# A change to a kernel

A Trainium2 kernel in Tile. Each change is traced through the code before it is run; then its result is given, and at the end why.

## The inputs

From the reference program:

~~~python
D_MODEL = 2048
BATCH = 1
SEQ = 512
DEPTH = 1
CHUNK = 64
LEFT_CHUNKS = 8
BAND = LEFT_CHUNKS + 1
N_HEADS = 16
HEAD_DIM = 64
ATTN_WIDTH = N_HEADS * HEAD_DIM
MAX_REL = 128
POOL_WINDOWS = (2, 4, 8, 16)
N_POOL_GROUPS = len(POOL_WINDOWS)
POOL_WIDTH = D_MODEL // 2
POOL_GROUP = POOL_WIDTH // N_POOL_GROUPS
IN_WIDTH = 3 * ATTN_WIDTH + POOL_WIDTH + 2 * D_MODEL
D_FF = ((8 * D_MODEL + 3 * 256 - 1) // (3 * 256)) * 256
EPS = 1e-6
NEG_INF = -1e30
kernel_name = "hybrid_chunk_attn_pool_gated_block"
_drawn_inputs = setup_inputs
def setup_inputs(seed: int = 0) -> dict:
    key = jax.random.key(seed)
    ks = jax.random.split(key, 16)
    f32 = jnp.float32
    def nrm(k, shape, fan_in):
        return jax.random.normal(k, shape, f32) * (fan_in ** -0.5)
    def gain(k, shape):
        return 1.0 + 0.02 * jax.random.normal(k, shape, f32)
    return {
        "x": jax.random.normal(ks[0], (BATCH, SEQ, D_MODEL), f32),
        "norm_mix": gain(ks[1], (DEPTH, D_MODEL)),
        "w_in": nrm(ks[2], (DEPTH, D_MODEL, IN_WIDTH), D_MODEL),
        "rel_bias": 0.1 * jax.random.normal(ks[3], (DEPTH, N_HEADS, 2 * MAX_REL + 1), f32),
        "pool_w": nrm(ks[4], (DEPTH, N_POOL_GROUPS, POOL_GROUP, POOL_GROUP), POOL_GROUP),
        "pool_scale": gain(ks[5], (DEPTH, POOL_WIDTH)),
        "w_branch_a": nrm(ks[6], (DEPTH, ATTN_WIDTH, D_MODEL), ATTN_WIDTH),
        "w_branch_b": nrm(ks[7], (DEPTH, POOL_WIDTH, D_MODEL), POOL_WIDTH),
        "w_out": nrm(ks[8], (DEPTH, D_MODEL, D_MODEL), D_MODEL),
        "norm_ffn": gain(ks[9], (DEPTH, D_MODEL)),
        "w_gate_up": nrm(ks[10], (DEPTH, D_MODEL, 2 * D_FF), D_MODEL),
        "w_down": nrm(ks[11], (DEPTH, D_FF, D_MODEL), D_FF),
        "norm_final": gain(ks[12], (D_MODEL,)),
    }
def setup_inputs(seed=0):
    import zlib
    import numpy as np
    out = dict(_drawn_inputs(seed))
    spreads = {}
    factors = {'norm_mix': 5.199,
     'rel_bias': 8.0,
     'pool_scale': 5.705,
     'norm_ffn': 14.193,
     'norm_final': 8.448}
    for name, (base, spread) in spreads.items():
        noise = np.random.default_rng([zlib.crc32(name.encode()), seed]).standard_normal(out[name].shape)
        drawn = base * np.exp(spread * noise) if base else spread * noise
        out[name] = __import__('jax').numpy.asarray(drawn.astype(out[name].dtype))
    for name, factor in factors.items():
        out[name] = (out[name] * factor).astype(out[name].dtype)
    return out
~~~

## The kernel

This version passes the check below. Parts that the changes do not touch are left out, as marked.

~~~python
import math
from collections import deque
from contextlib import ExitStack
import concourse.bass as bass
import concourse.tile as tile
from concourse import mybir
from concourse._compat import with_exitstack
from concourse.masks import make_identity
F32 = mybir.dt.float32
F32R = mybir.dt.float32r
AF = mybir.ActivationFunctionType
ALU = mybir.AluOpType
AX = mybir.AxisListType
P = 128
EPS = 1e-6
# ... lines 16 to 32 stand in the diff
    tc: tile.TileContext,
    x: bass.AP,
    norm_mix: bass.AP,
    w_in: bass.AP,
    rel_bias: bass.AP,
    pool_w: bass.AP,
    pool_scale: bass.AP,
    w_branch_a: bass.AP,
    w_branch_b: bass.AP,
    w_out: bass.AP,
    norm_ffn: bass.AP,
    w_gate_up: bass.AP,
    w_down: bass.AP,
    norm_final: bass.AP,
    out: bass.AP,
):
    nc = tc.nc
    _, S, D = x.shape
    NT = S // P
    KD = D // P
    H = rel_bias.shape[1]
    AW = w_branch_a.shape[1]
    DH = AW // H
    KA = AW // P
    PWID = w_branch_b.shape[1]
# ... lines 58 to 72 stand in the diff
        serial[0] += 1
        if pool is not None:
            return pool.tile([P, 512], dt, tag="b", name=f"{name}_{serial[0]}")
        return slots.tile([P, 512], dt, tag="t", name=f"{name}_{serial[0]}")
    def bank(kind):
        serial[0] += 1
        return psum.tile([P, 512], F32, tag=kind, name=f"ps{kind}_{serial[0]}", bufs=3 if kind == "d" else 5)
    mm = nc.tensor.matmul
    units = []
    def rows(w, r0, nk, c0, ncol):
        return w[r0:r0 + nk * P, c0:c0 + ncol].rearrange("(k p) c -> p k c", p=P)
    def add_panel(w, nk, c0, r0=0, cuts=None):
        k = 0
        for n in cuts or [KU] * (nk // KU):
            units.append((rows(w, r0 + k * P, n, c0, CU), n))
            k += n
# ... lines 89 to 117 stand in the diff
        i = state["use"]
        state["use"] += 1
        ready = i + (SPLIT if i >= len(FIRST_CUTS) else 2)
        hi_to(ready)
        if i < len(FIRST_CUTS):
            lo_to(ready)
# ... lines 124 to 130 stand in the diff
    def step():
        now, later[:] = list(later), []
        for fn in now:
            fn()
        since[0] += 1
        if waiting and since[0] >= spacing[0]:
            active.append(waiting.popleft())
            since[0] = 0
        for g in list(active):
            if next(g, "end") == "end":
                active.remove(g)
        for n in behind:
            lo_to(n)
            load_to(n + AHEAD)
        behind.clear()
    def drain():
        while active or waiting or later:
            step()
    def product(ps, wh, wl, ah, al, start, stop):
        mm(ps, wl, ah, start=start, stop=False)
        mm(ps, wh, ah, start=False, stop=False)
        mm(ps, wh, al, start=False, stop=stop)
    def panel(nk, ah, al, evac, before=None, kind="d"):
        banks = [bank(kind), bank(kind)]
        k0, half = 0, 0
        while k0 < nk:
            hi, lo, n = next_unit()
            for oc in range(2):
                if before is not None:
                    before(half)
                half += 1
                for k in range(n):
                    kk = k0 + k
                    c = slice(oc * P, (oc + 1) * P)
                    product(banks[oc], hi[:, k, c], lo[:, k, c], ah[kk], al[kk], kk == 0, kk == nk - 1)
                step()
                if k0 + n == nk:
                    evac(oc, banks[oc])
            k0 += n
    def split(src, name, scale=None, pool=None):
        h = slot(F32R, name + "h", pool)
        l = slot(F32R, name + "l", pool)
        if scale is None:
            nc.scalar.activation(h, src, AF.Copy)
            later.append(lambda: nc.vector.tensor_tensor(l, src, h.bitcast(F32), op=ALU.subtract))
        else:
            nc.scalar.activation(h, src, AF.Copy, scale=scale)
            later.append(lambda: nc.vector.scalar_tensor_tensor(
                l, src, scale, h.bitcast(F32), op0=ALU.mult, op1=ALU.subtract))
        return h, l
    def newton(y, a, t):
        nc.vector.tensor_tensor(t, y, y, op=ALU.mult)
        nc.vector.tensor_tensor(t, t, a, op=ALU.mult)
        nc.vector.tensor_scalar(y, y, -0.5, None, op0=ALU.mult)
        nc.vector.scalar_tensor_tensor(y, t, -3.0, y, op0=ALU.add, op1=ALU.mult)
    NB = AW // CU
    for i in range(NB):
        for part in range(3):
            add_panel(w_in, KD, part * AW + i * CU, cuts=FIRST_CUTS if i == part == 0 else None)
    for i in range(PWID // CU):
        add_panel(w_in, KD, 3 * AW + i * CU)
    GA, GB = 3 * AW + PWID, 3 * AW + PWID + D
    n_blk = D // CU
    b_order = [("g", 0), ("g", 1)] + [x for i in range(n_blk) for x in ((("y", i), ("g", i + 2)))]
    b_order = [x for x in b_order if x[1] < n_blk]
    for what, i in b_order:
        if what == "g":
            add_panel(w_in, KD, GB + i * CU)
        else:
            add_panel(w_branch_b, KB, i * CU)
# ... lines 201 to 239 stand in the diff
        if c != 1:
            load_to(min(AHEAD, c or 1))
    ident = const.tile([P, P], F32, name="ident")
    make_identity(nc, ident)
    warm = slot(mybir.dt.bfloat16, "warm")
# ... lines 245 to 252 stand in the diff
    nc.gpsimd.dma_start(rb_sb[:, 0:2 * MAX_REL + 1], rel_bias[0])
    nc.gpsimd.dma_start(grow2[0:KD], norm_ffn.rearrange("o (k p) -> (o k) p", p=P))
    nc.gpsimd.dma_start(grow2[KD:], pool_scale.rearrange("o (k p) -> (o k) p", p=P))
    w_ps = bank("d")
    for _ in range(WARM):
        mm(w_ps, warm[:, :P], warm, start=True, stop=True)
    gains = const.tile([P, 2 * KD + KB], F32, name="gains")
# ... lines 260 to 266 stand in the diff
        j = k * P - x_cols[c][0]
# ... lines 268 to 288 stand in the diff
            nc.vector.tensor_tensor_reduce(out=junk[:, :x_cols[c][1]], in0=xn[c][:, t], in1=xn[c][:, t], scale=1.0,
                                           scalar=0.0, op0=ALU.mult, op1=ALU.add, accum_out=ssq[:, t, c:c + 1])
            if t % 2:
                yield
    def row_rstd(ss, y, a, tmp):
        nc.vector.tensor_reduce(a, ss, axis=AX.X, op=ALU.add)
        nc.vector.tensor_scalar(a, a, 1.0 / D, EPS, op0=ALU.mult, op1=ALU.add)
        nc.scalar.activation(y, a, AF.Sqrt)
        nc.vector.reciprocal(y, y)
        newton(y, a, tmp)
    def first_norm(then):
        yield
        yield
        for c in range(len(x_cols)):
            yield from squares(c)
        row_rstd(ssq, rstd, small[:, 0], small[:, 1])
        yield
        ps = bank("a")
# ... lines 307 to 309 left out
        ps = bank("a")
# ... lines 311 to 315 left out
    last = 2 * MAX_REL
# ... lines 317 to 321 left out
    def evac_q(pair, ps):
        tmp = slot(F32, "qf")
# ... lines 324 to 327 left out
        def rest():
            nc.vector.tensor_tensor(qa[HIHALF], tmp[LOHALF], qa.bitcast(F32)[LOHALF], op=ALU.subtract)
            nc.vector.tensor_tensor(qb[LOHALF], tmp[HIHALF], qb.bitcast(F32)[HIHALF], op=ALU.subtract)
        later.append(rest)
        Q[2 * pair], Q[2 * pair + 1] = qa, qb
    def evac_k(pair, ps):
        tmp = slot(F32, "kf")
        nc.vector.tensor_tensor(tmp, ps, r_bc, op=ALU.mult)
        ka, kb, kl = slot(F32R, "ka"), slot(F32R, "kb"), slot(F32R, "kl")
# ... lines 337 to 340 left out
        def rest():
            nc.vector.tensor_tensor(kl[LOHALF], tmp[LOHALF], ka.bitcast(F32)[LOHALF], op=ALU.subtract)
            nc.vector.tensor_tensor(kl[HIHALF], tmp[HIHALF], kb.bitcast(F32)[HIHALF], op=ALU.subtract)
# ... lines 344 to 346 left out
    def panel_v(i, pool):
        banks = [bank("d"), bank("d")]
        k0 = 0
        while k0 < KD:
            hi, lo, n = next_unit()
            for b in range(2):
                for k in range(n):
                    kk = k0 + k
                    for t in (2 * b, 2 * b + 1):
                        o = banks[b][:, (t % 2) * CU:(t % 2 + 1) * CU]
                        tok = slice(t * P, (t + 1) * P)
                        first = kk == 0 and t % 2 == 0
                        final = kk == KD - 1
# ... lines 360 to 379 left out
    def attention(h):
        i, pair, odd = h // (CU // DH), h // 2, h % 2
        hh = h % (CU // DH)
# ... lines 383 to 385 left out
        nc.sync.dma_start(bias, bass.AP(tensor=rb_dram.tensor, offset=rb_dram.offset + h * BW + 1,
                                        ap=[[1, P], [1, 512]]))
# ... lines 388 to 390 left out
        ps = {}
        def scores(t):
# ... lines 393 to 397 left out
            tok = slice(t * P, (t + 1) * P)
# ... lines 399 to 467 left out
        done = 0
# ... lines 469 to 483 left out
    def turn_ahead(half):
        for k in X_TURNS.get(half, ()):
            turn_x(k)
    q0 = []
    def q0_evac():
        for m in range(2):
            evac_q(m, q0[m])
            yield
    midpool = ctx.enter_context(ExitStack())
    mid = None
    turn_x(0)
    lo_to(1)
    turn_x(1)
    norm_gen = first_norm(q0_evac)
    active.append(norm_gen)
# ... lines 499 to 505 stand in the diff
            xpool.close()
            mid = midpool.enter_context(tc.tile_pool(name="mid", bufs=N_SLOTS_B, reuse_waits="tile"))
        else:
            panel(KD, XH, XL, lambda oc, ps, i=i: evac_q(2 * i + oc, ps))
            panel(KD, XH, XL, lambda oc, ps, i=i: evac_k(2 * i + oc, ps))
        panel_v(i, mid)
        for h in range(CU // DH):
            waiting.append(attention(i * (CU // DH) + h))
    U = {}
# ... lines 515 to 521 stand in the diff
    YBH, YBL = {}, {}
    def pooling(g):
        w = WINDOWS[g]
        pw = slot(F32, "pw")
        nc.sync.dma_start(pw.rearrange("p (k e) -> p k e", k=2), pool_w[g].rearrange("(k p) e -> p k e", p=P))
        pwh, pwl = split(pw, "pw")
        yield
        dh, dl = [], []
        for j in range(2):
            u = U.pop(2 * g + j)
            prev, sh = u, 1
            while sh < w:
                s = slot(F32, "s")
                nc.vector.tensor_tensor(s[:, sh:], prev[:, sh:], prev[:, :512 - sh], op=ALU.add)
# ... lines 536 to 541 left out
            nc.vector.tensor_tensor(d[:, :w], d[:, :w], u[:, :w], op=ALU.subtract)
            a, b = split(d, "d")
            dh.append(a)
            dl.append(b)
            yield
        yield
        for e in range(2):
            ps = bank("a")
            for k in range(2):
                c = slice(k * 256 + e * P, k * 256 + (e + 1) * P)
                product(ps, pwh[:, c], pwl[:, c], dh[k], dl[k], k == 0, k == 1)
            m = 2 * g + e
            yield
            YBH[m], YBL[m] = split(ps, "yb", gains[:, 2 * KD + m:2 * KD + m + 1], mid)
            yield
# ... lines 557 to 563 stand in the diff
        nc.scalar.activation(SG[m], SG[m], AF.Sigmoid)
    def evac_b(m, ps):
        T[m] = SG.pop(m)
        nc.vector.tensor_tensor(T[m], ps, T[m], op=ALU.mult)
# ... lines 568 to 578 stand in the diff
            if i == 1:
                drain()
        else:
            panel(KB, YBH, YBL, lambda oc, ps, i=i: evac_b(2 * i + oc, ps))
    YAH, YAL = {}, {}
    def split_ya():
        for j in range(KA):
            YAH[j], YAL[j] = split(YA[j], "ya", pool=mid)
            if j % 2:
# ... lines 588 to 740 stand in the diff
def kernel(**inputs):
# ... lines 742 to 748 stand in the diff
        arrays[f"in_{name}"] = a
        args.append(nc.dram_tensor(f"in_{name}", a.shape, mybir.dt.from_np(a.dtype), kind="ExternalInput").ap())
    args.append(nc.dram_tensor("out_0", _OUT, F32, kind="ExternalOutput").ap())
    with tile.TileContext(nc) as tc:
        hybrid_block_kernel(tc, *args)
    r = run_bass_kernel_spmd(nc, [arrays], core_ids=[0])
    return r.results[0]["out_0"]
~~~

## The check

Each version is built for the chip and then run in the instruction-level simulator with its race detector on. The run must end, and the outputs must be finite and agree with the reference within bounds. A version can fail by a data race, a semaphore race, a deadlock, NaN or inf, wrong values, a read of memory that it has not written, or a refusal by the build. The simulator fills memory that was never written with NaN and refuses most reads of bytes that still belong to an earlier tile. Tile gives a tile its slot at its first write; tiles of one tag take their slots in the order in which the code first writes them, while other ready work may be reordered; a deadlock over slots is found when the kernel is built. The race detector takes semaphore waits and drains, with what follows from them, as order. Queue order serves between TensorE's matmuls and transposes, except in the row-tile case below; on another engine it does not order a compute instruction's write after an earlier compute instruction's read, whatever the distance. It also counts as data races, when nothing orders them, two engines on one PSUM bank and 32-partition quadrant, reads included; two matmuls from different row tiles of one tiling mode into one bank and quadrant; and two Pool instructions in which different Q7 cores both read or both write the same 16 partitions, the cores being counted from each operand's start partition. A wait on an engine's compute instruction covers its earlier compute instructions. Most reads of SBUF or PSUM bytes last written under another tensor's name are refused, padding included.

## Change 1, to the kernel above

~~~diff
--- before.py
+++ after.py
@@ -16,17 +16,21 @@
 NEG_INF = -1e30
 MAX_REL = 128
 WINDOWS = (2, 4, 8, 16)
-N_SLOTS = 64
+N_SLOTS = 31
 N_SLOTS_B = 16
 KU = 4
 CU = 256
 AHEAD = 3
 SPLIT = 3
 FIRST_CUTS = (2, 2, 4, 4, 4)
-FF_BLOCKS = (12, 12, 10, 10)
-KT_LAST = 4
-M_EARLY = 10
 WARM = 7
+PRODUCTS = ("P1", "P5", "P6", "P3", "P7", "P2", "P4")
+NP = len(PRODUCTS)
+NPAIR = 4
+N_RAW2 = 6
+N_C = 6
+LOAD_AHEAD = 7
+T_BY_DMA = False
 @with_exitstack
 def hybrid_block_kernel(
     ctx: ExitStack,
@@ -58,15 +62,20 @@
     KB = PWID // P
     F = w_down.shape[1]
     KF = F // P
-    assert S == 512 and DH == 64 and sum(FF_BLOCKS) == KF
+    assert S == 512 and DH == 64
     x = x[0]
     w_in, w_out, w_gate_up, w_down = w_in[0], w_out[0], w_gate_up[0], w_down[0]
     w_branch_a, w_branch_b, pool_w = w_branch_a[0], w_branch_b[0], pool_w[0]
     out = out[0]
     const = ctx.enter_context(tc.tile_pool(name="const", bufs=1))
     stage = ctx.enter_context(tc.tile_pool(name="stage", bufs=1))
-    slots = ctx.enter_context(tc.tile_pool(name="slots", bufs=N_SLOTS))
-    psum = ctx.enter_context(tc.tile_pool(name="psum", bufs=1, space=bass.MemoryType.PSUM))
+    early = ctx.enter_context(ExitStack())
+    const1 = early.enter_context(tc.tile_pool(name="const1", bufs=1))
+    slots = early.enter_context(tc.tile_pool(name="slots", bufs=N_SLOTS))
+    xtiles = ctx.enter_context(ExitStack())
+    xhl = xtiles.enter_context(tc.tile_pool(name="xhl", bufs=2 * KD, side="right"))
+    early_ps = ctx.enter_context(ExitStack())
+    psum = early_ps.enter_context(tc.tile_pool(name="psum", bufs=1, space=bass.MemoryType.PSUM))
     ctx.enter_context(tc.manual_schedule())
     serial = [0]
     def slot(dt=F32, name="t", pool=None):
@@ -89,29 +98,32 @@
         assert k == nk
     state = {"load": 0, "hi": 0, "lo": 0, "use": 0}
     raw_t, hi_t, lo_t, behind = {}, {}, {}, []
+    def staged(kind, i, dt=F32R):
+        return stage.tile([P, KU * CU], dt, tag=kind, name=f"{kind}{i}", bufs=AHEAD if kind == "raw" else SPLIT)
+    def ku(t, nk):
+        return t[:, :nk * CU].rearrange("p (k c) -> p k c", c=CU)
     def load_to(n):
         while state["load"] < min(n, len(units)):
             i = state["load"]
             ap, nk = units[i]
-            raw_t[i] = stage.tile([P, KU, CU], F32, tag="raw", name=f"raw{i}", bufs=AHEAD)
-            nc.sync.dma_start(raw_t[i][:, :nk], ap)
+            raw_t[i] = staged("raw", i, F32)
+            nc.sync.dma_start(ku(raw_t[i], nk), ap)
             state["load"] += 1
     def hi_to(n):
         while state["hi"] < min(n, len(units)):
             i = state["hi"]
-            nk = units[i][1]
+            m = units[i][1] * CU
             load_to(i + 1)
-            hi_t[i] = stage.tile([P, KU, CU], F32R, tag="hi", name=f"hi{i}", bufs=SPLIT)
-            nc.scalar.activation(hi_t[i][:, :nk], raw_t[i][:, :nk], AF.Copy)
+            hi_t[i] = staged("hi", i)
+            nc.scalar.activation(hi_t[i][:, :m], raw_t[i][:, :m], AF.Copy)
             state["hi"] += 1
     def lo_to(n):
         while state["lo"] < min(n, len(units)):
             i = state["lo"]
-            nk = units[i][1]
+            m = units[i][1] * CU
             hi_to(i + 1)
-            lo_t[i] = stage.tile([P, KU, CU], F32R, tag="lo", name=f"lo{i}", bufs=SPLIT)
-            nc.vector.tensor_tensor(lo_t[i][:, :nk], raw_t[i][:, :nk], hi_t[i][:, :nk].bitcast(F32),
-                                    op=ALU.subtract)
+            lo_t[i] = staged("lo", i)
+            nc.vector.tensor_tensor(lo_t[i][:, :m], raw_t[i][:, :m], hi_t[i].bitcast(F32)[:, :m], op=ALU.subtract)
             del raw_t[i]
             state["lo"] += 1
     def next_unit():
@@ -124,7 +136,8 @@
         else:
             behind.append(ready)
         load_to(ready + AHEAD - 1)
-        return hi_t.pop(i), lo_t.pop(i), units[i][1]
+        nk = units[i][1]
+        return ku(hi_t.pop(i), nk), ku(lo_t.pop(i), nk), nk
     active, waiting, later = [], deque(), []
     since = [99]
     spacing = [6]
@@ -201,39 +214,12 @@
     for i in range(n_blk):
         add_panel(w_in, KD, GA + i * CU)
         add_panel(w_branch_a, KA, i * CU)
-    for i in range(n_blk):
-        add_panel(w_out, KD, i * CU)
-    def cuts_of(n):
-        cuts = []
-        while n:
-            m = KU if n > 2 * KU or n == KU or n == 2 * KU else min(KU, (n + 1) // 2)
-            cuts.append(m)
-            n -= m
-        return cuts
-    ff_order = []
-    starts = [sum(FF_BLOCKS[:b]) for b in range(len(FF_BLOCKS))]
-    for b, n in enumerate(FF_BLOCKS):
-        for f in range(0, n, 2):
-            if b == 0 or f > 0:
-                ff_order.append(("gu", b, f))
-        if b + 1 < len(FF_BLOCKS):
-            ff_order.append(("gu", b + 1, 0))
-        ff_order.append(("down", b, 0))
-    for what, b, f in ff_order:
-        if what == "gu":
-            c = (starts[b] + f) * P
-            add_panel(w_gate_up, KD, c)
-            add_panel(w_gate_up, KD, F + c)
-        else:
-            for i in range(D // CU):
-                n = FF_BLOCKS[b] - (KT_LAST if b == len(FF_BLOCKS) - 1 else 0)
-                add_panel(w_down, n, i * CU, starts[b] * P, cuts_of(n))
     x_cols = [(0, 128), (128, 128), (256, 256), (512, 512), (1024, 512), (1536, 512)]
     xpool = ctx.enter_context(ExitStack())
     xn_pool = xpool.enter_context(tc.tile_pool(name="xn", bufs=1, reuse_waits="tile"))
     xn = [xn_pool.tile([P, NT, n], F32, name=f"xn{c}") for c, (f0, n) in enumerate(x_cols)]
-    grow = const.tile([KD, P], F32, name="grow")
-    grow2 = const.tile([KD + KB, P], F32, name="grow2")
+    grow = const1.tile([KD, P], F32, name="grow")
+    grow2 = const1.tile([KD + KB, P], F32, name="grow2")
     nc.sync.dma_start(grow, norm_mix.rearrange("o (k p) -> (o k) p", p=P))
     for c, (f0, n) in enumerate(x_cols):
         nc.sync.dma_start(xn[c], x[:, f0:f0 + n].rearrange("(t p) f -> p t f", p=P))
@@ -245,8 +231,6 @@
     nc.vector.memset(warm, 0.0)
     ones = slot(F32, "ones")[:, :P]
     nc.vector.memset(ones, 1.0)
-    onesr = const.tile([P, P], F32R, name="onesr")
-    nc.vector.tensor_copy(onesr, ones)
     nc.scalar.activation(ones, ones, AF.Copy)
     BW = 640
     rb_sb = slot(F32, "rb")[:H]
@@ -260,7 +244,6 @@
     g_ps = bank("a")
     nc.tensor.transpose(g_ps[:, :KD], grow, ident[:KD, :KD])
     nc.vector.tensor_copy(gains[:, :KD], g_ps[:, :KD])
-    xt_dram = tc.dram_tile([KD, P, 512], F32, name="xt_dram")
     XH, XL = [None] * KD, [None] * KD
     def turn_x(k):
         c = max(c for c, (f0, n) in enumerate(x_cols) if f0 <= k * P)
@@ -268,21 +251,16 @@
         ps = bank("a")
         for t in range(NT):
             nc.tensor.transpose(ps[:, t * P:(t + 1) * P], xn[c][:, t, j:j + P], ident)
-        XH[k], XL[k], xt = slot(F32R, "xh"), slot(F32R, "xl"), slot(F32, "xt")
+        XH[k], XL[k] = (xhl.tile([P, 512], F32R, tag="x", name=f"x{n}{k}") for n in "hl")
+        xt = slot(F32, "xt")
         g = gains[:, k:k + 1]
         nc.scalar.activation(XH[k], ps, AF.Copy, scale=g)
         nc.scalar.activation(xt, ps, AF.Copy)
         nc.vector.scalar_tensor_tensor(XL[k], xt, g, XH[k].bitcast(F32), op0=ALU.mult, op1=ALU.subtract)
-        spills.append((k, xt))
-    spills = []
-    def spill():
-        for k, xt in spills:
-            nc.sync.dma_start(xt_dram[k], xt)
-            yield
     ssq = const.tile([P, NT, len(x_cols)], F32, name="ssq")
-    junk = const.tile([P, 512], F32, name="junk")
-    rstd = const.tile([P, NT], F32, name="rstd")
-    r_bc = const.tile([P, 512], F32, name="r_bc")
+    junk = const1.tile([P, 512], F32, name="junk")
+    rstd = const1.tile([P, NT], F32, name="rstd")
+    r_bc = const1.tile([P, 512], F32, name="r_bc")
     small = const.tile([P, 2, NT], F32, name="small")
     def squares(c):
         for t in range(NT):
@@ -499,7 +477,6 @@
     for i in range(NB):
         if i == 0:
             panel(KD, XH, XL, lambda oc, ps: q0.append(ps), turn_ahead, "a")
-            active.append(spill())
             panel(KD, XH, XL, lambda oc, ps: evac_k(oc, ps))
             for _ in norm_gen:
                 pass
@@ -515,7 +492,7 @@
     def evac_u(m, ps):
         U[m] = slot(F32, "u", mid)
         nc.vector.tensor_tensor(U[m], ps, r_bc, op=ALU.mult)
-    inv_cnt = const.tile([P, len(WINDOWS), 16], F32, name="inv_cnt")
+    inv_cnt = const1.tile([P, len(WINDOWS), 16], F32, name="inv_cnt")
     for g, w in enumerate(WINDOWS):
         for t in range(w):
             nc.gpsimd.memset(inv_cnt[:, g, t:t + 1], 1.0 / (t + 1))
@@ -557,7 +534,8 @@
     for i in range(PWID // CU):
         panel(KD, XH, XL, lambda oc, ps, i=i: evac_u(2 * i + oc, ps))
         active.append(pooling(i))
-    SG, T, MH, ML = {}, {}, {}, {}
+    SG, T = {}, {}
+    m_dram = {}
     def evac_gate(m, ps):
         SG[m] = slot(F32, "sg")
         nc.vector.tensor_tensor(SG[m], ps, r_bc, op=ALU.mult)
@@ -568,11 +546,9 @@
     def evac_a(m, ps):
         s = SG.pop(m)
         nc.vector.tensor_tensor(s, ps, s, op=ALU.mult)
-        nc.vector.tensor_tensor(T[m], T[m], s, op=ALU.add)
-    def merged(ms):
-        for m in ms:
-            MH[m], ML[m] = split(T.pop(m), "m")
-            yield
+        nc.vector.tensor_tensor(s, T.pop(m), s, op=ALU.add)
+        m_dram[m] = tc.dram_tile([P, 512], F32, name=f"m_dram{m}")
+        nc.gpsimd.dma_start(m_dram[m], s)
     for what, i in b_order:
         if what == "g":
             panel(KD, XH, XL, lambda oc, ps, i=i: evac_gate(2 * i + oc, ps))
@@ -588,153 +564,436 @@
                 yield
     for _ in split_ya():
         step()
+    late = ctx.enter_context(ExitStack())
+    pools = {}
+    righted = ctx.enter_context(ExitStack())
+    def forms_pool(which, side):
+        pools[which] = (righted if side == "right" else late).enter_context(
+            tc.tile_pool(name=f"forms{which}", bufs=1, side=side, reuse_waits="tile"))
+    def new_forms(which):
+        serial[0] += 1
+        return {p: pools[which].tile([P, NPAIR, 2, 256], F32R, tag=f"f{p}", name=f"f{p}_{serial[0]}") for p in PRODUCTS}
+    live = [0]
+    def new_half():
+        while live[0] >= 2:
+            yield
+        live[0] += 1
+        serial[0] += 1
+        return pools["half"].tile([P, 2, 2, 512], F32, tag="h", name=f"half_{serial[0]}", bufs=2)
+    building = [False]
+    def build(forms, h, half):
+        while building[0]:
+            yield
+        building[0] = True
+        yield from build_forms(forms, h, half)
+        live[0] -= 1
+        building[0] = False
+    def build_forms(forms, h, half):
+        prs = slice(2 * h, 2 * h + 2)
+        a11, a12 = half[:, :, 0, 0:256], half[:, :, 1, 0:256]
+        a21, a22 = half[:, :, 0, 256:512], half[:, :, 1, 256:512]
+        serial[0] += 1
+        s = pools["half"].tile([P, 2, 256], F32, tag="s", name=f"s_{serial[0]}", bufs=1)
+        s3 = pools["half"].tile([P, 2, 256], F32, tag="s3", name=f"s3_{serial[0]}", bufs=1)
+        tt = nc.vector.tensor_tensor
+        plan = [("P1", a11, 1, None), ("P5", s, 1, lambda: tt(s, a22, a21, op=ALU.subtract)),
+                ("P6", s, -1, lambda: tt(s, s, a11, op=ALU.add)),
+                ("P3", s, 1, lambda: tt(s, s, a12, op=ALU.subtract)),
+                ("P7", s3, 1, lambda: tt(s3, a11, a21, op=ALU.subtract)), ("P2", a12, 1, None), ("P4", a22, 1, None)]
+        for p, src, sign, make in plan:
+            if make:
+                make()
+            hi, lo = forms[p][:, prs, 0], forms[p][:, prs, 1]
+            nc.scalar.activation(hi, src, AF.Copy, scale=float(sign))
+            yield
+            if sign > 0:
+                tt(lo, src, hi.bitcast(F32), op=ALU.subtract)
+            else:
+                nc.vector.scalar_tensor_tensor(lo, src, -1.0, hi.bitcast(F32), op0=ALU.mult, op1=ALU.subtract)
+    def build_merged(forms, kb):
+        hs = []
+        for h in range(2):
+            half = yield from new_half()
+            for j in range(4):
+                nc.sync.dma_start(half[:, j // 2, j % 2], m_dram[8 * kb + 4 * h + j])
+            hs.append(half)
+            yield
+        for h in range(2):
+            yield from build(forms, h, hs[h])
     for i in range(n_blk):
         panel(KD, XH, XL, lambda oc, ps, i=i: evac_gate(2 * i + oc, ps))
         if i == n_blk - 1:
-            active.append(merged(range(M_EARLY, 2 * i)))
+            XH = XL = None
+            xtiles.close()
+            forms_pool("A", "right")
+            pools["half"] = righted.enter_context(tc.tile_pool(name="half", bufs=2, side="right", reuse_waits="tile"))
+            fo = new_forms("A")
+            active.append(build_merged(fo, 0))
+            spacing[0] = 0
         panel(KA, YAH, YAL, lambda oc, ps, i=i: evac_a(2 * i + oc, ps))
-        if 2 * i < M_EARLY:
-            active.append(merged(range(2 * i, 2 * i + 2)))
-    active.append(merged(range(2 * n_blk - 2, 2 * n_blk)))
-    step()
-    step()
-    step()
-    X1, HH, HL = {}, {}, {}
-    acc = [None]
-    def evac_o(m, ps):
-        xt = slot(F32, "xt", mid)
-        nc.sync.dma_start(xt, xt_dram[m])
-        X1[m] = xt
-        nc.vector.tensor_tensor(xt, ps, xt, op=ALU.add)
-        sq = slot(F32, "sq")
-        nc.scalar.activation(sq, xt, AF.Square)
-        g = gains[:, KD + m:KD + m + 1]
+    drain()
+    midpool.close()
+    early.close()
+    early_ps.close()
+    forms_pool("B", "left")
+    rawp = late.enter_context(tc.tile_pool(name="raw2", bufs=N_RAW2, reuse_waits="tile"))
+    cpools = [late.enter_context(tc.tile_pool(name="c", bufs=N_C, reuse_waits="tile"))]
+    ps2 = late.enter_context(tc.tile_pool(name="psum2", bufs=1, space=bass.MemoryType.PSUM, reuse_waits="tile"))
+    def ctile():
+        serial[0] += 1
+        return cpools[-1].tile([P, 2, 512], F32, tag="c", name=f"c_{serial[0]}")
+    def bank2(kind):
+        serial[0] += 1
+        if kind == "a":
+            return ps2.tile([P, 512], F32, tag="a", name=f"psa_{serial[0]}", bufs=2)
+        return ps2.tile([P, 2, 512], F32, tag=kind, name=f"ps{kind}_{serial[0]}", bufs=2 if kind == "x" else 1)
+    jobs, wunits = [], []
+    class Job:
+        def __init__(self, w, k0, npair, c1, c2, forms, done, acc=None, preload=None):
+            self.w, self.k0, self.npair, self.c, self.forms = w, k0, npair, (c1, c2), forms
+            self.done, self.acc, self.preload = done, acc, preload
+            self.base = len(wunits)
+            self.nh = npair // 2
+            jobs.append(self)
+            for p in PRODUCTS:
+                for h in range(self.nh):
+                    wunits.append((self, p, h))
+            self.raw = {}
+        def quarter(self, s, f, h):
+            r0 = (self.k0 + 4 * h) * P
+            v = self.w[r0:r0 + 4 * P, self.c[f]:self.c[f] + 512]
+            return v.rearrange("(k s p) c -> s p k c", s=2, p=P)[s]
+        def at(self, p, h):
+            return self.base + PRODUCTS.index(p) * self.nh + h
+    loads = []
+    def plan_loads():
+        for j in jobs:
+            for h in range(j.nh):
+                loads.append((j.at("P1", h), j, "11", h))
+                loads.append((j.at("P5", h) - (4 if T_BY_DMA else 0), j, "t1" if T_BY_DMA else "12", h))
+                loads.append((j.at("P6", h), j, "22", h))
+                if T_BY_DMA:
+                    loads.append((j.at("P7", h) - 4, j, "t3", h))
+                loads.append((j.at("P2", h), j, "21", h))
+        loads.sort(key=lambda x: x[0])
+    def rawtile(j, q, h):
+        serial[0] += 1
+        name = f"r{q}_{serial[0]}"
+        if q == ("t1" if T_BY_DMA else "11"):
+            t = stage.tile([P, KU * CU], F32, tag="raw", name=name, bufs=AHEAD)
+        else:
+            t = rawp.tile([P, KU * CU], F32, tag="r", name=name)
+        j.raw[q, h] = t
+        return t
+    def wide(t):
+        return t.rearrange("p (k c) -> p k c", c=512)
+    def load2_to(n):
+        while loads and loads[0][0] <= n:
+            _, j, q, h = loads.pop(0)
+            t = rawtile(j, q, h)
+            s, f = {"11": (0, 0), "12": (0, 1), "21": (1, 0), "22": (1, 1), "t1": (0, 0), "t3": (1, 1)}[q]
+            nc.sync.dma_start(wide(t), j.quarter(s, f, h))
+            if q[0] == "t":
+                nc.gpsimd.dma_start(wide(t), j.quarter(0, 1, h), accum_op=ALU.add)
+    st2 = {"t": 0, "hi": 0, "lo": 0}
+    def source(i):
+        j, p, h = wunits[i]
+        a = ("t1" if T_BY_DMA else "11") if p in ("P5", "P6") else "11"
+        q = {"P1": "11", "P5": a, "P6": a, "P3": "22", "P7": "t3" if T_BY_DMA else "12", "P2": "21", "P4": "21"}[p]
+        return j.raw[q, h]
+    def t_to(n):
+        while st2["t"] < min(n, len(wunits)):
+            i = st2["t"]
+            j, p, h = wunits[i]
+            r = {q: t for (q, hh), t in j.raw.items() if hh == h}
+            run = r.get("t1", r.get("11"))
+            lo2_to(i - j.nh + 1)
+            if p == "P5" and not T_BY_DMA:
+                nc.vector.tensor_tensor(run, run, r["12"], op=ALU.add)
+            elif p == "P6":
+                nc.vector.tensor_tensor(run, run, r["22"], op=ALU.add)
+            elif p == "P7" and not T_BY_DMA:
+                nc.vector.tensor_tensor(r["12"], r["12"], r["22"], op=ALU.add)
+            elif p == "P4":
+                nc.vector.tensor_tensor(r["21"], r["21"], run, op=ALU.add)
+            st2["t"] += 1
+    def hi2_to(n):
+        while st2["hi"] < min(n, len(wunits)):
+            i = st2["hi"]
+            t_to(i + 1)
+            hi_t[-1 - i] = staged("hi", f"w{i}")
+            nc.scalar.activation(hi_t[-1 - i], source(i), AF.Copy)
+            st2["hi"] += 1
+    def lo2_to(n):
+        while st2["lo"] < min(n, len(wunits)):
+            i = st2["lo"]
+            hi2_to(i + 1)
+            lo_t[-1 - i] = staged("lo", f"w{i}")
+            nc.vector.tensor_tensor(lo_t[-1 - i], source(i), hi_t[-1 - i].bitcast(F32), op=ALU.subtract)
+            st2["lo"] += 1
+    TOK = (slice(0, P), slice(P, 2 * P))
+    def run_job(j):
+        forms = j.forms
+        X = Y = Z = None
+        a = p5 = u2 = None
+        for n, p in enumerate(PRODUCTS):
+            if p == "P1":
+                X = ps = bank2("x")
+            elif p == "P5":
+                Y = ps = bank2("y")
+            elif p == "P2":
+                Z = ps = bank2("y")
+            else:
+                ps = Y if p == "P3" else X
+            for h in range(j.nh):
+                i = j.base + n * j.nh + h
+                load2_to(i + LOAD_AHEAD)
+                t_to(i + SPLIT + 1)
+                hi2_to(i + SPLIT)
+                hi, lo = wide(hi_t.pop(-1 - i)), wide(lo_t.pop(-1 - i))
+                for t in range(2):
+                    for k in range(2):
+                        fh, fl = forms[p][:, 2 * h + k, 0, TOK[t]], forms[p][:, 2 * h + k, 1, TOK[t]]
+                        first = p in ("P1", "P5", "P2") and h == 0 and k == 0
+                        last = h == j.nh - 1 and k == 1
+                        mm(ps[:, t], fh, lo[:, k], start=first, stop=False, skip_group_check=True)
+                        mm(ps[:, t], fh, hi[:, k], start=False, stop=False, skip_group_check=True)
+                        mm(ps[:, t], fl, hi[:, k], start=False, stop=last, skip_group_check=True)
+                if h == j.nh - 1:
+                    if p == "P1":
+                        a = ctile()
+                        nc.scalar.activation(a, X, AF.Copy)
+                        if j.acc:
+                            nc.gpsimd.dma_start(a, j.acc["11"], accum_op=ALU.add)
+                    elif p == "P5":
+                        p5 = ctile()
+                        nc.scalar.activation(p5, Y, AF.Copy, scale=-1.0)
+                        if j.acc:
+                            nc.gpsimd.dma_start(p5, j.acc["22"], accum_op=ALU.add)
+                    elif p == "P6":
+                        u2 = ctile()
+                        nc.scalar.activation(u2, X, AF.Copy, scale=-1.0)
+                    elif p == "P3":
+                        nc.vector.tensor_tensor(u2, u2, Y, op=ALU.subtract)
+                        if j.acc:
+                            nc.gpsimd.dma_start(u2, j.acc["12"], accum_op=ALU.add)
+                        j.done("12", u2)
+                    elif p == "P7":
+                        nc.vector.tensor_tensor(p5, p5, X, op=ALU.subtract)
+                        j.done("22", p5)
+                        if j.acc:
+                            c21 = ctile()
+                            nc.sync.dma_start(c21, j.acc["21"])
+                    elif p == "P2":
+                        nc.vector.tensor_tensor(a, a, Z, op=ALU.add)
+                        j.done("11", a)
+                    elif p == "P4":
+                        if j.acc:
+                            nc.vector.tensor_tensor(c21, c21, X, op=ALU.add)
+                        else:
+                            c21 = ctile()
+                            nc.scalar.activation(c21, X, AF.Copy)
+                        j.done("21", c21)
+                step()
+                lo2_to(i + SPLIT)
+    def tok2(ap, th, c0):
+        return ap[th * 256:(th + 1) * 256, c0:c0 + 512].rearrange("(t p) c -> p t c", p=P)
+    BLK = ("11", "12", "21", "22")
+    x1p = {(p, b): tc.dram_tile([P, 2, 512], F32, name=f"x1p{p}{b}") for p in range(2) for b in BLK}
+    x1d = {(p, b): tc.dram_tile([P, 2, 512], F32, name=f"x1d{p}{b}") for p in range(2) for b in BLK}
+    ssq1 = const.tile([P, NT, 4], F32, name="ssq1")
+    sq = const.tile([P, 512], F32, name="sq")
+    r2 = const.tile([P, NT], F32, name="r2")
+    fin = const.tile([P, 2, NT], F32, name="fin")
+    halves = {}
+    def turned(src, th, half, scale):
+        for c2 in range(2):
+            ps = bank2("a")
+            for c in range(2):
+                for t in range(2):
+                    nc.tensor.transpose(ps[:, (2 * c + t) * P:(2 * c + t + 1) * P],
+                                        src[:, t, (2 * c2 + c) * P:(2 * c2 + c + 1) * P], ident)
+            yield
+            o = half[:, c2, :, th * 256:(th + 1) * 256]
+            v = ps.rearrange("p (s n) -> p s n", s=2)
+            if scale is None:
+                nc.scalar.activation(o, v, AF.Copy)
+            else:
+                for s in range(2):
+                    nc.scalar.activation(o[:, s], v[:, s], AF.Copy, scale=scale(2 * c2 + s))
+    def x1_ready(p, b, c):
+        th, fb = int(b[0]) - 1, int(b[1]) - 1
+        nc.gpsimd.dma_start(x1d[p, b], c)
+        yield
+        for t in range(2):
+            nc.scalar.activation(sq, c[:, t], AF.Square,
+                                 accum_out=ssq1[:, 2 * th + t, 2 * p + fb:2 * p + fb + 1])
+            yield
+        if (p, fb) not in halves:
+            halves[p, fb] = None
+            halves[p, fb] = yield from new_half()
+        while halves[p, fb] is None:
+            yield
+        m0 = KD + p * 8 + fb * 4
+        yield from turned(c, th, halves[p, fb], lambda n: gains[:, m0 + n:m0 + n + 1])
+        if th == 1:
+            if p not in gu_forms:
+                gu_forms[p] = new_forms("AB"[p])
+            yield from build(gu_forms[p], fb, halves.pop((p, fb)))
+    def wait_then(n, g):
+        for _ in range(n):
+            yield
+        yield from g
+    def in_turn(*gs):
+        for g in gs:
+            yield from g
+    def o_done(kb, p):
+        ready = set()
+        def done(b, c):
+            if kb == 0:
+                nc.gpsimd.dma_start(x1p[p, b], c)
+                return
+            ready.add(b)
+            active.append(wait_then(4 if b == "12" else 2, x1_ready(p, b, c)))
+        return done
+    gu_forms = {}
+    def second_norm():
+        row_rstd(ssq1, r2, fin[:, 0], fin[:, 1])
+        yield
+    NG = F // 512
+    gp = {(p, b): tc.dram_tile([P, 2, 512], F32, name=f"gp{p}_{b}") for p in range(NG) for b in BLK}
+    hid = {}
+    def hidden(p, th, gate, up):
+        for t in range(2):
+            nc.scalar.activation(gate[:, t], gate[:, t], AF.Silu, scale=r2[:, 2 * th + t:2 * th + t + 1])
+        yield
+        for t in range(2):
+            nc.vector.scalar_tensor_tensor(up[:, t], up[:, t], r2[:, 2 * th + t:2 * th + t + 1], gate[:, t],
+                                           op0=ALU.mult, op1=ALU.mult)
+            yield
+        yield
+        if p not in hid:
+            hid[p] = yield from new_half()
+        yield from turned(up, th, hid[p], None)
+        if th == 1:
+            yield from build_down(p)
+    def g_done(kb, p):
+        got = {}
+        def done(b, c):
+            if kb == 0:
+                nc.gpsimd.dma_start(gp[p, b], c)
+                return
+            got[b] = c
+            if b == "11":
+                active.append(hidden(p, 0, got["11"], got["12"]))
+            elif b == "21":
+                active.append(hidden(p, 1, got["21"], got["22"]))
+        return done
+    d_forms = {}
+    down_run = [0]
+    def build_down(p):
+        b, h = p // 2, p % 2
+        while b < n_down - 1 and down_run[0] < 2 * b:
+            yield
+        if b not in d_forms:
+            d_forms[b] = new_forms("B" if b == n_down - 1 else "A")
+        yield from build(d_forms[b], h, hid.pop(p))
+    n_down = (NG + 1) // 2
+    ssq2 = const.tile([P, NT, 4], F32, name="ssq2")
+    r3 = const.tile([P, 2, NT], F32, name="r3")
+    def d_done(b, p):
+        def done(blk, c):
+            if b < n_down - 1:
+                nc.gpsimd.dma_start(x1d[p, blk], c, accum_op=ALU.add)
+            else:
+                last_done(p, blk, c)
+        return done
+    ys = {}
+    def last_done(p, blk, c):
+        th, fb = int(blk[0]) - 1, int(blk[1]) - 1
+        ys[p, blk] = y = c
         def rest():
-            if acc[0] is None:
-                acc[0] = sq
+            for t in range(2):
+                col = ssq2[:, 2 * th + t, 2 * p + fb:2 * p + fb + 1]
+                nc.scalar.activation(sq, y[:, t], AF.Square, accum_out=col)
+                f0 = p * 1024 + fb * 512
+                nc.gpsimd.tensor_tensor(y[:, t], y[:, t], gf[:, f0:f0 + 512], op=ALU.mult)
+                yield
+        if p == 1 and blk in ("11", "21"):
+            active.append(in_turn(rest(), store(th)))
+        else:
+            active.append(wait_then(3 if blk == "12" else 0, rest()))
+    def store(th):
+        r = fin[:, 0, 2 * th:2 * th + 2]
+        ss = ssq2[:, 2 * th:2 * th + 2]
+        row_rstd(ss, r, r3[:, 0, 2 * th:2 * th + 2], r3[:, 1, 2 * th:2 * th + 2])
+        yield
+        for t in range(2):
+            for n in range(4):
+                p, fb = n // 2, n % 2
+                y = ys[p, BLK[2 * th + fb]][:, t]
+                o = out[(2 * th + t) * P:(2 * th + t + 1) * P, n * 512:(n + 1) * 512]
+                rr = fin[:, 0, 2 * th + t:2 * th + t + 1]
+                if n % 2 == 0:
+                    nc.vector.tensor_scalar(y, y, rr, None, op0=ALU.mult)
+                    nc.sync.dma_start(o, y)
+                else:
+                    nc.scalar.activation(y, y, AF.Copy, scale=rr)
+                    nc.scalar.dma_start(o, y)
+            yield
+    order = [("o", kb, p) for kb in range(2) for p in range(2)] + [("g", 0, p) for p in range(NG)]
+    for p in range(NG):
+        order.append(("g", 1, p))
+        if p >= 2 and p % 2 == 0 and p < NG - 1:
+            order += [("d", p // 2 - 1, 0), ("d", p // 2 - 1, 1)]
+    order += [("d", b, p) for b in (n_down - 2, n_down - 1) for p in range(2)]
+    for what, b, p in order:
+        if what == "o":
+            acc = {k: tok2(x, int(k[0]) - 1, p * 1024 + (int(k[1]) - 1) * 512) for k in BLK}
+            if b == 1:
+                acc = {k: x1p[p, k] for k in BLK}
+            Job(w_out, 8 * b, NPAIR, p * 1024, p * 1024 + 512, None, o_done(b, p), acc)
+        elif what == "g":
+            acc = {k: gp[p, k] for k in BLK} if b else None
+            Job(w_gate_up, 8 * b, NPAIR, p * 512, F + p * 512, None, g_done(b, p), acc)
+        else:
+            npair = min(NPAIR, (KF - 8 * b) // 2)
+            acc = {k: x1d[p, k] for k in BLK} if b == n_down - 1 else None
+            Job(w_down, 8 * b, npair, p * 1024, p * 1024 + 512, None, d_done(b, p), acc)
+    plan_loads()
+    o_forms = {0: fo}
+    def build_o1():
+        o_forms[1] = new_forms("B")
+        yield from build_merged(o_forms[1], 1)
+    load2_to(LOAD_AHEAD - 2)
+    lo2_to(SPLIT - 1)
+    for n, (what, b, p) in enumerate(order):
+        j = jobs[n]
+        if what == "o":
+            if (b, p) == (0, 0):
+                active.append(build_o1())
+            j.forms = o_forms[b]
+        elif what == "g":
+            if (b, p) == (0, 0):
+                active.append(wait_then(14, second_norm()))
+            if b == 0:
+                j.forms = gu_forms[0]
             else:
-                nc.vector.tensor_tensor(acc[0], acc[0], sq, op=ALU.add)
-        later.append(rest)
-        HH[m], HL[m] = split(xt, "h2", g)
-    for i in range(n_blk):
-        panel(KD, MH, ML, lambda oc, ps, i=i: evac_o(2 * i + oc, ps))
-    MH = ML = None
-    r2 = const.tile([P, 512], F32, name="r2")
-    def second_norm():
-        yield
-        yield
-        ah, al = split(acc[0], "acc")
-        yield
-        ps = bank("a")
-        mm(ps, onesr, al, start=True, stop=False)
-        mm(ps, onesr, ah, start=False, stop=True)
-        yield
-        var, tmp = slot(F32, "var"), slot(F32, "tmp")
-        nc.vector.tensor_scalar(var, ps, 1.0 / D, EPS, op0=ALU.mult, op1=ALU.add)
-        nc.scalar.activation(r2, var, AF.Sqrt)
-        yield
-        nc.vector.reciprocal(r2, r2)
-        newton(r2, var, tmp)
-    waiting.append(second_norm())
-    DHH, DHL, SIL = {}, {}, {}
-    def evac_g(f, ps):
-        s = slot(F32, "sil")
-        nc.vector.tensor_tensor(s, ps, r2, op=ALU.mult)
-        nc.scalar.activation(s, s, AF.Silu)
-        SIL[f] = s
-    def evac_up(f, ps):
-        s = SIL.pop(f)
-        t = slot(F32, "up")
-        nc.vector.tensor_tensor(t, ps, r2, op=ALU.mult)
-        nc.vector.tensor_tensor(t, t, s, op=ALU.mult)
-        DHH[f], DHL[f] = split(t, "hid")
-    n_ch = D // 512
-    ssq2 = const.tile([P, NT, n_ch + 1], F32, name="ssq2")
-    fin = const.tile([P, NT, 3], F32, name="fin")
-    WH, WL, Y = {}, {}, {}
-    k_last = KF - KT_LAST
-    def last_weights():
-        raw = {}
-        order = [(k, c) for c in range(n_ch) for k in range(KT_LAST)]
-        def load(j):
-            if j < len(order):
-                k, c = order[j]
-                raw[j] = slot(F32, "wl")
-                nc.sync.dma_start(raw[j], w_down[(k_last + k) * P:(k_last + k + 1) * P, c * 512:(c + 1) * 512])
-        load(0)
-        load(1)
-        yield
-        for j, kc in enumerate(order):
-            load(j + 2)
-            WH[kc], WL[kc] = split(raw.pop(j), "w")
-            yield
-    def finish_chunk(c):
-        yield
-        pool = mid if c else None
-        for t in range(NT):
-            ps = bank("a")
-            for j in range(4):
-                nc.tensor.transpose(ps[:, j * P:(j + 1) * P], X1[4 * c + j][:, t * P:(t + 1) * P], ident)
-            Y[c, t] = slot(F32, "y", pool)
-            nc.scalar.activation(Y[c, t], ps, AF.Copy)
-            yield
-    def evac_d(m, ps, final):
-        nc.vector.tensor_tensor(X1[m], ps, X1[m], op=ALU.add)
-        if final and m % 4 == 3:
-            active.append(finish_chunk(m // 4))
-    for what, b, f in ff_order:
-        if what == "gu":
-            f0 = starts[b] + f
-            panel(KD, HH, HL, lambda oc, ps, f0=f0: evac_g(f0 + oc, ps))
-            panel(KD, HH, HL, lambda oc, ps, f0=f0: evac_up(f0 + oc, ps))
-            continue
-        final = b == len(FF_BLOCKS) - 1
-        if final:
-            active.append(last_weights())
-        fs = range(starts[b], k_last if final else starts[b] + FF_BLOCKS[b])
-        ah, al = [DHH[f] for f in fs], [DHL[f] for f in fs]
-        for i in range(n_blk):
-            panel(len(ah), ah, al, lambda oc, ps, i=i, final=final: evac_d(2 * i + oc, ps, final))
-    gf = []
-    for j in range(2):
-        g = stage.tile([P, KU, CU], F32, tag="raw", name=f"gf{j}", bufs=AHEAD)
-        nc.sync.dma_start(g.rearrange("p k c -> p (k c)"),
-                          bass.AP(tensor=norm_final.tensor, offset=norm_final.offset + j * KU * CU,
-                                  ap=[[0, P], [1, KU * CU]]))
-        gf.append(g.rearrange("p k c -> p (k c)"))
-    def evac_y(t, n, c0, nc_, ps):
-        y = Y[c0 // 512, t][:, c0 % 512:c0 % 512 + nc_]
-        nc.vector.tensor_tensor(y, ps[:, :nc_], y, op=ALU.add)
-        nc.scalar.activation(junk[:, :nc_], y, AF.Square, accum_out=ssq2[:, t, n:n + 1])
-        yg = slot(F32, "yg")[:, :nc_]
-        nc.gpsimd.tensor_tensor(yg, y, gf[c0 // 1024][:, c0 % 1024:c0 % 1024 + nc_], op=ALU.mult)
-        return yg
-    def store(t, pieces, ys):
-        r = fin[:, t, 0:1]
-        row_rstd(ssq2[:, t, :len(pieces)], r, fin[:, t, 1:2], fin[:, t, 2:3])
-        for n, (c0, nc_) in enumerate(pieces):
-            o = out[t * P:(t + 1) * P, c0:c0 + nc_]
-            if n % 2 == 0:
-                nc.vector.tensor_scalar(ys[n], ys[n], r, None, op0=ALU.mult)
-                nc.sync.dma_start(o, ys[n])
-            else:
-                nc.scalar.activation(ys[n], ys[n], AF.Copy, scale=r)
-                nc.scalar.dma_start(o, ys[n])
-    for t in range(NT):
-        tok = slice(t * P, (t + 1) * P)
-        pieces = [(c * 512, 512) for c in range(n_ch)]
-        if t == NT - 1:
-            pieces[-1:] = [(D - 512, 256), (D - 256, 256)]
-        ys = []
-        for n, (c0, nc_) in enumerate(pieces):
-            ps = bank("d")
-            c, f = c0 // 512, slice(c0 % 512, c0 % 512 + nc_)
-            for k in range(KT_LAST):
-                ah, al = DHH[k_last + k][:, tok], DHL[k_last + k][:, tok]
-                product(ps[:, :nc_], ah, al, WH[k, c][:, f], WL[k, c][:, f], k == 0, k == KT_LAST - 1)
-            step()
-            ys.append(evac_y(t, n, c0, nc_, ps))
-        store(t, pieces, ys)
+                j.forms = gu_forms[1]
+        else:
+            if b == n_down - 1 and p == 0:
+                while active:
+                    step()
+                righted.close()
+                ypool = late.enter_context(tc.tile_pool(name="y", bufs=8, reuse_waits="tile", side="right"))
+                gf = ypool.tile([P, D], F32, name="gf", bufs=1)
+                nc.gpsimd.dma_start(gf, bass.AP(tensor=norm_final.tensor, offset=norm_final.offset, ap=[[0, P], [1, D]]))
+                cpools.append(ypool)
+            j.forms = d_forms[b]
+        run_job(j)
+        down_run[0] += what == "d"
+    while active or later:
+        step()
 _INS = ["x", "norm_mix", "w_in", "rel_bias", "pool_w", "pool_scale", "w_branch_a", "w_branch_b",
         "w_out", "norm_ffn", "w_gate_up", "w_down", "norm_final"]
 _OUT = (1, 512, 2048)
@@ -742,7 +1001,7 @@
     import numpy as np
     import concourse.bacc as bacc
     from concourse.bass_utils import run_bass_kernel_spmd
-    nc = bacc.Bacc("TRN2", target_bir_lowering=False, num_devices=1)
+    nc = bacc.Bacc("TRN2", target_bir_lowering=False, num_devices=1, dynamic_dma_scratch_size=2048)
     arrays, args = {}, []
     for name in _INS:
         a = np.ascontiguousarray(inputs[name])
~~~

### Trace

**Step 1, the hunks.**
- Constants: `N_SLOTS` 31, seven `PRODUCTS`, `N_RAW2`/`N_C` 6, `LOAD_AHEAD` 7.
- Pools: `const1` and `slots` close early; X halves move to `xhl` (right, 32 slots); the first PSUM pool becomes closable.
- `staged`/`ku`: flat 1024-element tiles under tags raw, hi, lo.
- The out, gate/up and down units, `onesr` and the x spill are removed.
- `evac_a` stores to `m_dram`; `build_merged` reloads it.
- After the mixing half: forms A/B, `half`, `raw2`, `c`, `psum2`; jobs of seven products; generators for norm, hidden and down forms; a new final store.
- `dynamic_dma_scratch_size=2048`.

**Step 2, algebra.** Let d = a22-a21 and q = b11+b12. The forms are P1=a11, P5=d, P6=-(a11+d), P3=a11+d-a12, P7=a11-a21, P2=a12, P4=a22. `t_to` gives weights b11, q, q+b22, b22, b12+b22, b21, b21+q+b22.
- `u2` = -(P1+P6)-(P5+P3) = a11·b12+a12·b22.
- `p5` = -P5-(P1+P6+P7) = a21·b12+a22·b22.
- `a` = P1+P2.
- `c21` = P1+P6+P7+P4 = a21·b11+a22·b21.

All four are right. Token and K splits agree: `half[:, j // 2, j % 2]` and `"(k s p) c -> s p k c"` both pair chunks 2k+s.

**Step 3, PSUM.** x takes 2×2 banks, y 2, a 2: exactly 8. Each `ps[:, t]` is one 2 KiB bank, and `start=first` fires once per bank, in P1, P5 and P2. ACT reads X between products; the Trainium skill's PSUM page says such reads leave the bits alone and permits a synchronised mid-group read. Later `start=False` matmuls therefore add. Z takes Y's slot only after P3's `tensor_tensor(u2, u2, Y...)`.

**Step 4, SBUF bytes.** `const`: 512+160+96+32+64+2048+32+32+64+32 = 3072. Stage: 9×4096 = 36864. Forms: 7×8192 = 57344. Half pool: 16384+2048+2048 = 20480, so the right side is 77824.
- - End of mixing: 3072+36864+5408 (`const1`)+63680+32768+77824 = 219616.
- Late: 3072+36864+57344+24576+24576+77824 = 224256.

With 224 KiB active less a 2 KiB scratch, about 227,200 are available, so about 2,900 remain in the late phase. The final right side is 32768+8192, smaller.

**Step 5, in-place weights.** Could the P5 addition change `run` before P1's low part reads it? `t_to` first calls `lo2_to(i - j.nh + 1)`, which includes the preceding product for the same h. With nh=2, unit 2 forces lo 0; with nh=1, unit 1 forces lo 0. P4 changes r21 after P2's lo by the same line. The nested calls stop at the current `t` index, so there is no runaway recursion.

**Step 6, raw slots.** r11 of h=0 lives from P1 until P4's addition, unit 12, which `t_to(i + SPLIT + 1)` emits at i=9. Next-job r11 loads are units 14 and 15, emitted at i=7 and i=8. At i=8 a fourth tile meets three slots. Is this a cycle? The SP load waits for the DVE addition of unit 12. That needs r21 (unit 10, loaded at i=3), the running r11, and staging slots released by earlier matmuls. No SP instruction issued after the blocked load feeds it; the `c21` load comes at the end of i=9. The load is delayed, and the wait resolves. raw2 holds at most six: 12, 22 and 21, twice; 12 and 22 end near unit 9, before the next 12 is written.

**Step 7, hi/lo and c slots.** At unit i, hi covers i to i+2, three slots. For c, during the second out pass, 12 ends at step 16, 22 at 16, 11 at 18, 21 at 20 (counted from the job's start). The next job takes `a` at 15 and `p5` at 17: at most five live, of six. In the last down jobs, eight outputs meet eight `ypool` slots.

**Step 8, forms before use.** For p=0, fb=1 builds at steps 16 to 23, fb=0 at 23 to 30. The first gate/up job begins at 28 with P1 h=0, written at 23 and 24; P5 h=0 is used at 30, written at 24 and 25; P4 is written by 30, used at 40. The builder stays ahead. In `x1_ready`, block 12 waits four steps from u7 and 22 two steps from u9, so both start at 11; 12 is earlier in `active`, so the half is complete before the th=1 build.

**Step 9, halves and down forms.** Could `hidden(p, 0)` and `hidden(p, 1)` both enter `new_half`? In the gate phase one half at most is live when p asks (p=2 waits through the two d0 jobs, then frees at u7 of p=3), so `hid[p]` is set at u1, and th=1 looks at u3. `down_run[0] < 2 * b` keeps forms A until both earlier down jobs are emitted. p=1 builds during gate job p=2, before d0. p=10 uses forms B, free after the last gate job, and with KF=44 d5 has npair 2, thus only h=0.

**Step 10, final norm.** For the last job nh=1. Block 12's squares fall at steps 6 and 7; block 11's `rest` ends and `store(0)` starts at 7. Block 12 precedes it in `active`, so column t=1 is written first. `store(1)` starts at 8; 22's squares fell at 4 and 5. `second_norm` runs at 42, after the last ssq1 write at about 31.

**Step 11, DRAM and DMA.** `m_dram`, `x1p`, `gp` and `x1d` are tiles, so their write-then-read orders are generated. Accumulating copies are issued from `nc.gpsimd`, as the Trainium skill's DMA page requires; a c tile's later DVE addition is ordered through the tile. First reads: `m_dram[0..7]` are written in panels 0 to 3, before the last panel; 8 to 15 are read only after `drain()`.

**Step 12, early slots.** `slots` falls to 31, while 32 X tiles leave it, so other use has one slot less. T takes 16, YA 8, gates a few. The attention lines are left out, so that phase cannot be counted.

**Step 13, weighing.** No certain fault is found. The riskiest new access is the fourth raw load in step 6, closed by the unit 12 addition depending on nothing behind that load. Remaining doubts are slot deadlock in the unprinted attention part and the tight late space. The forecast is a pass.

Verdict before the run: it passes the check (chance of passing: 72 in 100).

### Result

The version passed the check. It also gave the right result on a Trainium2 chip.

## Why change 1 passed

A near version deadlocked:

~~~text
DeadlockException: Deadlock detected!
Tile r11_980_13013 (needed by I-13014, InstDMACopy from kernel.py::695) is waiting for a slot of tag 'raw' of pool 'stage' (bufs=3); all of that tag's slots are held by r11_957_12666, r11_958_12689, r11_979_12990.
Tile fP1_977_12958 (needed by I-12967, InstActivation from kernel.py::607) is waiting for a slot of tag 'fP1' of pool 'formsA' (bufs=1); all of that tag's slots are held by fP1_934_12315.
If the tiles on a line above must be live at the same time, raise bufs= for their tag or give some of them another tag.
  line 1006, in kernel: with tile.TileContext(nc) as tc:
~~~

From that version to this one:

~~~diff
--- before.py
+++ after.py
@@ -708,4 +708,5 @@
             r = {q: t for (q, hh), t in j.raw.items() if hh == h}
             run = r.get("t1", r.get("11"))
+            lo2_to(i - j.nh + 1)
             if p == "P5" and not T_BY_DMA:
                 nc.vector.tensor_tensor(run, run, r["12"], op=ALU.add)
@@ -890,6 +891,9 @@
         return done
     d_forms = {}
+    down_run = [0]
     def build_down(p):
         b, h = p // 2, p % 2
+        while b < n_down - 1 and down_run[0] < 2 * b:
+            yield
         if b not in d_forms:
             d_forms[b] = new_forms("B" if b == n_down - 1 else "A")
@@ -988,4 +992,5 @@
             j.forms = d_forms[b]
         run_job(j)
+        down_run[0] += what == "d"
     while active or later:
         step()
~~~

The easiest place to break is the reuse of forms A by the down projections. `forms_pool` has `bufs=1`, and `order` runs gate job p=2, then both d0 jobs, then gate job p=3. The half for p=2 is turned early in the first d0 job, at its step 5. Without a guard, `build_down` would call `new_forms("A")` there and emit its ScalarE write while d0 matmuls still to be emitted read the old forms A. Those matmuls need `hi` weights that ScalarE makes behind that write, so the wait closes on itself.

The near version shows this: `fP1_977_12958`, needed by an `InstActivation`, waits for a `formsA` slot held by `fP1_934_12315`. The `r11_980_13013` line is likely the same stall seen from the load queue, since raw tiles are released only after ScalarE and VectorE work. That these are the d0 and d1 forms is likely, not named by the message.

`while b < n_down - 1 and down_run[0] < 2 * b: yield`, with `down_run[0] += what == "d"` after `run_job(j)`, holds the p=2 build until gate job p=3. The other added line, `lo2_to(i - j.nh + 1)`, puts the low-part reads before the in-place weight additions (step 5); it does not delay the forms write that the message names. Block 5 skips the guard because it uses forms B, whose last reader is gate job p=10, already emitted.

The deciding rule is from the code and the message: under `manual_schedule()`, a one-slot tile must not be rewritten in program order ahead of readers still to be emitted that need what the writing engine makes behind that write.

The trace in hindsight. Step 9 decided it: it quotes `down_run[0] < 2 * b` and places the p=2 build after both d0 jobs, finishing at u7 of p=3, which recounts correctly. It does not say that the missing guard would deadlock, and step 13 ranks the fourth raw load as the riskiest access instead. The pass settles that load (no cycle), that the late pools of step 4 fit (not the exact number of spare bytes), and that 31 slots are enough in step 12, which rested on left-out attention lines.

To carry over. When generators refill a single-buffered operand tile between jobs, check for each refill that every job reading the old contents has already been emitted, since the refill's engine may also prepare those jobs' other operands.
